# A change to a kernel

A Trainium2 kernel in Tile. Each change is traced through the code before it is run; then its result is given, and at the end why.

## The inputs

From the reference program:

~~~python
D_MODEL = 2048
BATCH = 1
SEQ = 256
DEPTH = 2
N_A_LAYERS = DEPTH // 2
N_B_LAYERS = DEPTH - N_A_LAYERS
BLK = 128
ROPE_THETA = 500000.0
NORM_EPS = 1e-6
A_HEAD_DIM = 128
A_HEADS = D_MODEL // A_HEAD_DIM
A_ROT_DIM = A_HEAD_DIM // 4
A_GROUPS = ((128, 1), (512, 4), (2048, 16))
N_A_GROUPS = len(A_GROUPS)
A_GROUP_WIDTH = A_HEADS * A_HEAD_DIM
B_HEADS = D_MODEL // 128
B_NOPE_DIM = 128
B_ROPE_DIM = 64
B_V_DIM = 128
B_Q_LORA = 512
B_KV_LORA = 512
FFN_HIDDEN = -(-(8 * D_MODEL) // (3 * 256)) * 256
kernel_name = 'yoco_dilated_mla_hybrid'
_drawn_inputs = setup_inputs
def setup_inputs(seed: int = 0) -> dict:
    key = jax.random.key(seed)
    ks = jax.random.split(key, 16)
    def w(k, shape, fan_in):
        return jax.random.normal(k, shape, jnp.float32) * fan_in ** -0.5
    def gain(k, shape):
        return 1.0 + 0.02 * jax.random.normal(k, shape, jnp.float32)
    a_cols = N_A_GROUPS * 3 * A_GROUP_WIDTH
    return {
        'x': jax.random.normal(ks[0], (BATCH, SEQ, D_MODEL), jnp.float32),
        'attn_norm_g': gain(ks[1], (DEPTH, D_MODEL)),
        'ffn_norm_g': gain(ks[2], (DEPTH, D_MODEL)),
        'a_w_qkv': w(ks[3], (N_A_LAYERS, D_MODEL, a_cols), D_MODEL),
        'a_w_o': w(ks[4], (N_A_LAYERS, A_GROUP_WIDTH, D_MODEL), A_GROUP_WIDTH),
        'kv_norm_g': gain(ks[5], (D_MODEL,)),
        'b_w_kv_a': w(ks[6], (D_MODEL, B_KV_LORA + B_ROPE_DIM), D_MODEL),
        'b_kv_a_norm_g': gain(ks[7], (B_KV_LORA,)),
        'b_w_kv_b': w(ks[8], (B_KV_LORA, B_HEADS * (B_NOPE_DIM + B_V_DIM)), B_KV_LORA),
        'b_w_q_a': w(ks[9], (N_B_LAYERS, D_MODEL, B_Q_LORA), D_MODEL),
        'b_q_a_norm_g': gain(ks[10], (N_B_LAYERS, B_Q_LORA)),
        'b_w_q_b': w(ks[11], (N_B_LAYERS, B_Q_LORA, B_HEADS * (B_NOPE_DIM + B_ROPE_DIM)), B_Q_LORA),
        'b_w_o': w(ks[12], (N_B_LAYERS, B_HEADS * B_V_DIM, D_MODEL), B_HEADS * B_V_DIM),
        'ffn_w_gu': w(ks[13], (DEPTH, D_MODEL, 2 * FFN_HIDDEN), D_MODEL),
        'ffn_w_down': w(ks[14], (DEPTH, FFN_HIDDEN, D_MODEL), FFN_HIDDEN),
        'final_norm_g': gain(ks[15], (D_MODEL,)),
    }
def setup_inputs(seed=0):
    import zlib
    import numpy as np
    out = dict(_drawn_inputs(seed))
    spreads = {}
    factors = {'attn_norm_g': 6.712,
     'ffn_norm_g': 2.72,
     'kv_norm_g': 8.0,
     'b_kv_a_norm_g': 8.0,
     'b_q_a_norm_g': 8.0,
     'final_norm_g': 2.747}
    for name, (base, spread) in spreads.items():
        noise = np.random.default_rng([zlib.crc32(name.encode()), seed]).standard_normal(out[name].shape)
        drawn = base * np.exp(spread * noise) if base else spread * noise
        out[name] = __import__('jax').numpy.asarray(drawn.astype(out[name].dtype))
    for name, factor in factors.items():
        out[name] = (out[name] * factor).astype(out[name].dtype)
    return out
~~~

## The kernel

This version passes the check below.

~~~python
import math
from contextlib import ExitStack
import numpy as np
import concourse.bass as bass
import concourse.tile as tile
from concourse import mybir
from concourse._compat import with_exitstack
F32 = mybir.dt.float32
F32R = mybir.dt.float32r
I32 = mybir.dt.int32
AF = mybir.ActivationFunctionType
ALU = mybir.AluOpType
AX = mybir.AxisListType
P = 128
S = 256
NT = S // P
D = 2048
KD = D // P
HEADS = 16
A_GROUPS = ((128, 1), (512, 4), (2048, 16))
NG = len(A_GROUPS)
A_ROT = 32
THETA = 500000.0
EPS = 1e-6
LORA = 512
KL = LORA // P
ROPE = 64
NOPE = 128
QH = NOPE + ROPE
FF = 5632
KF = FF // P
NEG = -1e30
LAG_S, LAG_V = 2, 3
WARM = 10
FFN_PARTS = ((0, 16), (16, 16), (32, 12))
C_ID, C_MB, C_CB, C_SB = 0, 128, 512, 768
C_M0, C_M1, C_M2, C_CA, C_SA, C_END = 1024, 1536, 1792, 2048, 2304, 2560
SEVEN = (2, 4, 6)
SEVEN_A = (3, 6)
def shape_constants():
    c = np.zeros((P, C_END), np.float32)
    c[:, C_ID:C_ID + P] = np.eye(P, dtype=np.float32)
    def allowed(q, k, window, dil):
        dist = q - k
        return (dist >= 0) & (dist <= window) & (dist % dil == 0)
    def put(at, blocks):
        m = np.concatenate([allowed(q[:, None], k[None, :], w, d) for q, k, w, d in blocks], axis=1)
        c[:, at:at + m.shape[1]] = np.where(m, np.float32(0.0), np.float32(NEG))
    i = np.arange(P)
    par = (2 * i, 2 * i + 1)
    order = np.concatenate(par)
    put(C_M0, [(q, order, *A_GROUPS[0]) for q in par])
    put(C_M1, [(q, q, *A_GROUPS[1]) for q in par])
    put(C_M2, [(q, q, *A_GROUPS[2]) for q in par])
    put(C_MB, [(i, i, S, 1), (i + P, np.arange(S), S, 1)])
    def angles(dim):
        f = np.float32(THETA) ** (-np.arange(0, dim, 2, dtype=np.float32) / np.float32(dim))
        a = np.arange(S, dtype=np.float32)[:, None] * f.astype(np.float32)[None, :]
        return np.cos(a).T.astype(np.float32), np.sin(a).T.astype(np.float32)
    ca, sa = (t[:, order] for t in angles(A_ROT))
    c[:A_ROT, C_CA:C_CA + S] = np.concatenate([ca, ca], axis=0)
    c[:A_ROT, C_SA:C_SA + S] = np.concatenate([-sa, sa], axis=0)
    cb, sb = angles(ROPE)
    c[:, C_CB:C_CB + S] = np.concatenate([cb, cb, cb, cb], axis=0)
    c[:, C_SB:C_SB + S] = np.concatenate([-sb, sb, -sb, sb], axis=0)
    return c
class WeightStream:
    def __init__(self, nc, raw_pool, hl_pool, units, raw_bufs, ahead):
        self.nc, self.raw_pool, self.hl_pool, self.units = nc, raw_pool, hl_pool, units
        self.raw_bufs, self.ahead = raw_bufs, ahead
        self.raws, self.parts, self.sum_tiles = {}, {}, None
        self.n_raw = self.n_split = self.at = 0
    def load(self, upto):
        while self.n_raw < min(upto, len(self.units)):
            ap, _, form = self.units[self.n_raw]
            t = self.raw_pool.tile([P, 2048], F32, tag="raw", name="raw", bufs=self.raw_bufs)
            if form in ("eight", "seven"):
                v = t.rearrange("p (k n c) -> p k n c", n=2, c=512)
                for n in range(2):
                    self.nc.sync.dma_start(out=v[:, :, 1 - n, :], in_=ap[n])
                self.raws[self.n_raw] = t
                self.n_raw += 1
                continue
            _, nk, ncol = ap.shape
            v = t[:, :nk * ncol].rearrange("p (k c) -> p k c", c=ncol)
            self.nc.sync.dma_start(out=v, in_=ap)
            self.raws[self.n_raw] = v
            self.n_raw += 1
    def pieces(self, raw, hi, lo, form, gain):
        _, nk, ncol = raw.shape
        if form == "heads":
            for a, b, at in ((0, NOPE, 0), (NOPE, QH, 2 * NOPE)):
                src = raw.rearrange("p k (h e) -> p k h e", h=2)[:, :, :, a:b]
                dst = [t[:, :, at:at + 2 * (b - a)].rearrange("p k (h e) -> p k h e", h=2) for t in (hi, lo)]
                for hh in range(2):
                    yield src[:, :, hh, :], dst[0][:, :, hh, :], dst[1][:, :, hh, :], None
        elif gain is None:
            flat = lambda t: t.rearrange("p k c -> p (k c)")
            n = nk // 2
            for ks in (slice(0, n), slice(n, nk)):
                yield flat(raw[:, ks]), flat(hi[:, ks]), flat(lo[:, ks]), None
        else:
            for k in range(nk):
                src, dst = raw[:, k, :], [hi[:, k, :], lo[:, k, :]]
                if form == "dup":
                    src = src.unsqueeze(1).broadcast_to([P, 2, ncol])
                    dst = [t.rearrange("p (o c) -> p o c", o=2) for t in dst]
                yield src, dst[0], dst[1], gain[:, k:k + 1]
    def split(self, upto):
        nc = self.nc
        while self.n_split < min(upto, len(self.units)):
            self.load(self.n_split + 1)
            raw = self.raws.pop(self.n_split)
            _, gain, form = self.units[self.n_split]
            if form in ("eight", "seven"):
                self.parts[self.n_split] = self.split_blocks(raw, form)
                self.n_split += 1
                continue
            _, nk, ncol = raw.shape
            if form == "dup":
                ncol *= 2
            hi = self.hl_pool.tile([P, 2048], F32R, tag="hi", name="hi", bufs=self.ahead + 1)
            lo = self.hl_pool.tile([P, 2048], F32R, tag="lo", name="lo", bufs=self.ahead + 1)
            view = lambda t: t[:, :nk * ncol].rearrange("p (k c) -> p k c", c=ncol)
            hi, lo = view(hi), view(lo)
            for src, h, l, g in self.pieces(raw, hi, lo, form, gain):
                if g is None:
                    nc.scalar.copy(out=h, in_=src)
                    nc.vector.tensor_tensor(out=l, in0=src, in1=h.bitcast(F32), op=ALU.subtract)
                else:
                    nc.scalar.activation(out=h, in_=src, func=AF.Copy, scale=g)
                    nc.vector.scalar_tensor_tensor(out=l, in0=src, scalar=g, in1=h.bitcast(F32),
                                                   op0=ALU.mult, op1=ALU.subtract)
            self.parts[self.n_split] = (hi, lo)
            self.n_split += 1
    def halve(self, hi, lo, src):
        self.nc.scalar.copy(out=hi, in_=src)
        self.nc.vector.tensor_tensor(out=lo, in0=src, in1=hi.bitcast(F32), op=ALU.subtract)
    def split_blocks(self, raw, form):
        hi, lo = [self.hl_pool.tile([P, 2048], F32R, tag=n, name=n, bufs=self.ahead + 1) for n in ("hi", "lo")]
        blk = lambda t, i: t[:, i * 512:(i + 1) * 512]
        if form == "eight":
            for i in (slice(0, 1024), slice(1024, 2048)):
                self.halve(hi[:, i], lo[:, i], raw[:, i])
            return hi, lo
        i = slice(512, 2048)
        self.halve(hi[:, i], lo[:, i], raw[:, i])
        th, tl = self.sum_tiles()
        b12, b11, b22, b21 = [blk(raw, j) for j in range(4)]
        tt = self.nc.vector.tensor_tensor
        tt(out=b22, in0=b22, in1=b12, op=ALU.subtract)
        tt(out=b12, in0=b12, in1=b11, op=ALU.subtract)
        tt(out=b11, in0=b11, in1=b22, op=ALU.add)
        tt(out=b21, in0=b21, in1=b11, op=ALU.subtract)
        for i in (slice(0, 1024), slice(1024, 2048)):
            self.halve(th[:, i], tl[:, i], raw[:, i])
        return hi, lo, th, tl
    def remaining(self):
        return len(self.units) - self.at
    def next(self):
        self.split(self.at + self.ahead + 1)
        self.load(self.n_split + self.raw_bufs)
        got = self.parts.pop(self.at)
        self.at += 1
        return got
class Later:
    def __init__(self):
        self.now, self.items = 0, []
    def put(self, tiles, fn):
        self.items.append((self.now + tiles, fn))
    def tick(self):
        self.now += 1
        due = [fn for at, fn in self.items if at <= self.now]
        self.items = [i for i in self.items if i[0] > self.now]
        for fn in due:
            fn()
@with_exitstack
def kernel_body(ctx, tc, consts, x, attn_norm_g, ffn_norm_g, a_w_qkv, a_w_o, kv_norm_g,
                       b_w_kv_a, b_kv_a_norm_g, b_w_kv_b, b_w_q_a, b_q_a_norm_g, b_w_q_b, b_w_o,
                       ffn_w_gu, ffn_w_down, final_norm_g, out):
    nc = tc.nc
    mm = nc.tensor.matmul
    cpool = ctx.enter_context(tc.tile_pool(name="cpool", bufs=1))
    bigs = [ctx.enter_context(tc.tile_pool(name="big0", bufs=1))]
    rawp = ctx.enter_context(tc.tile_pool(name="rawp", bufs=3))
    hlp = ctx.enter_context(tc.tile_pool(name="hlp", bufs=3))
    small = ctx.enter_context(tc.tile_pool(name="small", bufs=2))
    tmp = ctx.enter_context(tc.tile_pool(name="tmp", bufs=2))
    ps_acc = ctx.enter_context(tc.tile_pool(name="ps_acc", bufs=2, space=bass.MemoryType.PSUM))
    ps_one = ctx.enter_context(tc.tile_pool(name="ps_one", bufs=4, space=bass.MemoryType.PSUM))
    def acc_tile():
        return ps_acc.tile([P, 2, 512], F32, tag="acc", name="acc")
    def bank():
        return ps_one.tile([P, 512], F32, tag="bank", name="bank")
    stage_a = ExitStack()
    a_pool = stage_a.enter_context(tc.tile_pool(name="stage_a", bufs=1))
    def big_tile(i, shape, dtype, name):
        return bigs[i].tile(shape, dtype, tag="big", name=name)
    ones = cpool.tile([P, P], F32, name="ones")
    nc.vector.memset(ones, 1.0)
    idle = bank()
    for _ in range(WARM):
        mm(out=idle[:, :P], lhsT=ones, rhs=ones, start=True, stop=True)
    ident = cpool.tile([P, P], F32, name="ident")
    nc.sync.dma_start(out=ident, in_=consts[:, C_ID:C_ID + P])
    def gain_cols(vec, name):
        n = vec.shape[0] // P
        row = tmp.tile([P, 2, S], F32, tag="t1", name=name + "_row")[:n, 0, :P]
        nc.scalar.dma_start(out=row, in_=vec.rearrange("(k p) -> k p", p=P))
        cols = cpool.tile([P, n], F32, name=name)
        def turn():
            ps = bank()
            nc.tensor.transpose(out=ps[:, :n], in_=row, identity=ident[:n, :n])
            nc.vector.tensor_copy(out=cols, in_=ps[:, :n])
        return cols, turn
    g_attn, turn_attn = gain_cols(attn_norm_g.rearrange("l d -> (l d)"), "g_attn")
    g_attn0, g_attn1 = g_attn[:, :KD], g_attn[:, KD:]
    rest = [ffn_norm_g.rearrange("l d -> (l d)"), kv_norm_g, b_kv_a_norm_g, b_q_a_norm_g[0]]
    n_rest = [v.shape[0] // P for v in rest]
    g_rest = cpool.tile([P, sum(n_rest)], F32, name="g_rest")
    cuts = [sum(n_rest[:i]) for i in range(len(rest) + 1)]
    g_ffn, g_kv, g_c, g_q = [g_rest[:, a:b] for a, b in zip(cuts, cuts[1:])]
    def load_rest():
        nc.sync.dma_start(out=cst_a[0], in_=consts[:, C_M0:])
        nc.sync.dma_start(out=cst, in_=consts[:, C_MB:C_M0])
        row = cpool.tile([sum(n_rest), P], F32, name="g_row")
        for v, a, b in zip(rest, cuts, cuts[1:]):
            nc.sync.dma_start(out=row[a:b, :], in_=v.rearrange("(k p) -> k p", p=P))
        def turn():
            n = sum(n_rest)
            ps = bank()
            nc.tensor.transpose(out=ps[:, :n], in_=row, identity=ident[:n, :n])
            nc.vector.tensor_copy(out=g_rest, in_=ps[:, :n])
        later.put(4, turn)
    units = []
    def add_unit(w, k0, nk, c0, ncol, gain=None, form=None):
        v = w.rearrange("(k p) c -> p k c", p=P)
        units.append((v[:, k0:k0 + nk, c0:c0 + ncol], None if gain is None else gain[:, k0:k0 + nk], form))
    wq = a_w_qkv[0]
    def qkv_col(g, which, head):
        return ((g * 3 + which) * HEADS + head) * P
    def paired(w, kp, at):
        v = w.rearrange("(k p) c -> p k c", p=P)
        return [v[:, 2 * kp:2 * kp + 2, b:b + 512] for b in at]
    for quad in range(HEADS // 4):
        if quad > 0:
            at = [qkv_col(g, 2, quad * 4) for g in range(2)]
            for kp in range(KD // 2):
                units.append((paired(wq, kp, at), None, "seven" if kp in SEVEN_A else "eight"))
        for g in range(NG) if quad == 0 else (2,):
            k = 0
            for nk in (2, 2, 4, 4, 4) if quad == g == 0 else (4, 4, 4, 4):
                add_unit(wq, k, nk, qkv_col(g, 2, quad * 4), 512)
                k += nk
        for pair in range(2):
            for g in range(NG):
                for which in range(2):
                    for k in range(0, KD, 8):
                        add_unit(wq, k, 8, qkv_col(g, which, quad * 4 + pair * 2), 256)
    def units_o(w):
        for c in range(0, D, 512):
            for k in range(0, HEADS, 4):
                add_unit(w, k, 4, c, 512)
    def units_ffn(layer):
        for k0, n in FFN_PARTS:
            for j in range(k0, k0 + n, 4):
                for kp in range(KD // 2):
                    units.append((paired(ffn_w_gu[layer], kp, (j * P, FF + j * P)), None,
                                  "seven" if j > 0 and kp in SEVEN else "eight"))
            for c in range(0, D, 512):
                for k in range(k0, k0 + n, 4):
                    add_unit(ffn_w_down[layer], k, 4, c, 512)
    units_o(a_w_o[0])
    units_ffn(0)
    for k in range(0, KD, 4):
        add_unit(b_w_q_a[0], k, 4, 0, 512, g_attn1)
    for k in range(0, KD, 4):
        add_unit(b_w_kv_a, k, 4, 0, 512, g_kv)
    for k in range(0, KD, 8):
        add_unit(b_w_kv_a, k, 8, LORA, ROPE, g_kv, form="dup")
    for hp in range(HEADS // 2):
        add_unit(b_w_kv_b, 0, KL, hp * 512, 512)
        add_unit(b_w_q_b[0], 0, KL, hp * 2 * QH, 2 * QH, form="heads")
    units_o(b_w_o[0])
    units_ffn(1)
    ws = WeightStream(nc, rawp, hlp, units, raw_bufs=3, ahead=2)
    later = Later()
    xt = a_pool.tile([P, NT, D], F32, name="xt")
    oT_f = xt.rearrange("p t (h s) -> p (t h) s", s=S)
    sums_a = [a_pool.tile([P, 2048], F32R, name=n) for n in ("th_a", "tl_a")]
    ws.sum_tiles = lambda: sums_a
    xv = x[0].rearrange("(p t) d -> p t d", t=NT)
    X_CHUNKS = ((0, 256), (256, 256), (512, 512), (1024, 512), (1536, 512))
    for i, (c0, w) in enumerate(X_CHUNKS):
        nc.sync.dma_start(out=xt[:, :, c0:c0 + w], in_=xv[:, :, c0:c0 + w])
        ws.load(i + 1)
    cst, cst_a = cpool.tile([P, C_M0 - C_MB], F32, name="cst"), []
    later.put(3, load_rest)
    def con(at, n, rows=P):
        t, base = (cst, C_MB) if at < C_M0 else (cst_a[0], C_M0)
        return t[:rows, at - base:at - base + n]
    cos_b, sin_b = con(C_CB, S), con(C_SB, S)
    mhalf = cpool.tile([P, NT], F32, name="mhalf")
    nc.vector.memset(mhalf, -0.5)
    def put_split(dst_hi, dst_lo, src, scale=None):
        if scale is None:
            nc.scalar.copy(out=dst_hi, in_=src)
            nc.vector.tensor_tensor(out=dst_lo, in0=src, in1=dst_hi.bitcast(F32), op=ALU.subtract)
        else:
            nc.scalar.activation(out=dst_hi, in_=src, func=AF.Copy, scale=scale)
            nc.vector.scalar_tensor_tensor(out=dst_lo, in0=src, scalar=scale, in1=dst_hi.bitcast(F32),
                                           op0=ALU.mult, op1=ALU.subtract)
    def squares(src, total, on_vector=False):
        n = src.shape[-1]
        junk = tmp.tile([P, 2, S], F32, tag="t1", name="junk")
        junk = junk.rearrange("p a b -> p (a b)")[:, :n]
        if on_vector:
            nc.vector.tensor_tensor_reduce(out=junk, in0=src, in1=src, scale=1.0, scalar=0.0,
                                           op0=ALU.mult, op1=ALU.add, accum_out=total)
        else:
            nc.scalar.activation(out=junk, in_=src, func=AF.Square, accum_out=total)
    def transposed(srcs, dstT, k0, gain):
        n = srcs[0].shape[-1] // P
        for j in range(0, n, 2):
            ps = bank()
            for jj in range(2):
                for t in range(NT):
                    nc.tensor.transpose(out=ps[:, jj * S + t * P:jj * S + (t + 1) * P],
                                        in_=srcs[t][:, (j + jj) * P:(j + jj + 1) * P], identity=ident)
            if gain is None:
                pv = ps.rearrange("p (k t) -> p k t", t=S)
                ks = slice(k0 + j, k0 + j + 2)
                put_split(dstT[:, ks, 0:S], dstT[:, ks, S:2 * S], pv)
            else:
                for jj in range(2):
                    k = k0 + j + jj
                    put_split(dstT[:, k, 0:S], dstT[:, k, S:2 * S], ps[:, jj * S:(jj + 1) * S], gain[:, k:k + 1])
    def rsqrt_mean(ssq, n, dst):
        v = small.tile([P, NT], F32, name="rsq_v", tag="rsq_v")[:, :ssq.shape[-1]]
        nc.vector.tensor_scalar(out=v, in0=ssq, scalar1=1.0 / n, scalar2=EPS, op0=ALU.mult, op1=ALU.add)
        nc.gpsimd.tensor_tensor(out=dst, in0=v, in1=mhalf[:, :ssq.shape[-1]], op=ALU.pow)
    def token_scale(ssq, name):
        s = small.tile([P, NT], F32, name="ssum", tag="ssum")
        nc.vector.reduce_sum(out=s, in_=ssq, axis=AX.X)
        r = small.tile([P, NT], F32, name=name, tag=name, bufs=2)
        rsqrt_mean(s, D, r)
        return r
    def across(r, name):
        dg = tmp.tile([P, S], F32, tag="diag", name="diag", bufs=1)
        for t in range(NT):
            nc.vector.tensor_scalar(out=dg[:, t * P:(t + 1) * P], in0=ident, scalar1=r[:, t:t + 1],
                                    scalar2=None, op0=ALU.mult)
        ps = bank()
        mm(out=ps[:, :S], lhsT=ones, rhs=dg, start=True, stop=True)
        R = small.tile([P, S], F32, name=name, tag=name, bufs=1)
        nc.vector.tensor_copy(out=R, in_=ps[:, :S])
        return R
    def times_row(dst, R, n):
        nc.vector.tensor_tensor(out=dst, in0=dst, in1=R.unsqueeze(1).broadcast_to([P, n, S]), op=ALU.mult)
    def w_stationary(acc, hi, lo, xT, k0, first, last, cols):
        nk = hi.shape[1]
        for i, sl in enumerate(cols):
            for kk in range(nk):
                mm(out=acc[:, i, :], lhsT=sl(hi, kk), rhs=xT[:, k0 + kk, :], start=first and kk == 0, stop=False)
        for i, sl in enumerate(cols):
            for kk in range(nk):
                mm(out=acc[:, i, 0:S], lhsT=sl(lo, kk), rhs=xT[:, k0 + kk, 0:S], start=False,
                   stop=last and kk == nk - 1)
    def col(i, n=P):
        return lambda t, kk: t[:, kk, i * n:(i + 1) * n]
    def x_stationary(acc, hi, lo, xT, k0, first, last, rhs=None, ncol=512, ts=range(NT)):
        rhs = rhs or (lambda t, kk: t[:, kk, :])
        nk = hi.shape[1]
        for kk in range(nk):
            k = k0 + kk
            for t in ts:
                st, sp = first and kk == 0, last and kk == nk - 1
                xh = xT[:, k, t * P:(t + 1) * P]
                xl = xT[:, k, S + t * P:S + (t + 1) * P]
                mm(out=acc[:, t, :ncol], lhsT=xh, rhs=rhs(hi, kk), start=st, stop=False)
                mm(out=acc[:, t, :ncol], lhsT=xh, rhs=rhs(lo, kk), start=False, stop=False)
                mm(out=acc[:, t, :ncol], lhsT=xl, rhs=rhs(hi, kk), start=False, stop=sp)
    def product(stationary, xT, K, **kw):
        acc = acc_tile()
        k = 0
        while k < K:
            hi, lo = ws.next()
            nk = hi.shape[1]
            stationary(acc, hi, lo, xT, k, k == 0, k + nk == K, **kw)
            later.tick()
            k += nk
        return acc
    def power_of_two(rstd):
        r2, rem = [small.tile([P, NT], F32, tag=m, name=m) for m in ("r2", "rem")]
        nc.vector.tensor_scalar(out=r2.bitcast(I32), in0=rstd.bitcast(I32), scalar1=0x7F800000,
                                scalar2=None, op0=ALU.bitwise_and)
        nc.vector.tensor_scalar(out=rem.bitcast(I32), in0=rstd.bitcast(I32), scalar1=0x007FFFFF,
                                scalar2=0x3F800000, op0=ALU.bitwise_and, op1=ALU.bitwise_or)
        return r2, rem
    def scaled(xT, kp, R):
        x2 = xT[:, 2 * kp:2 * kp + 2, :].rearrange("p k (h s) -> p k h s", s=S)
        by = R.unsqueeze(1).unsqueeze(1).broadcast_to([P, 2, 2, S])
        nc.vector.tensor_tensor(out=x2, in0=x2.bitcast(F32), in1=by, op=ALU.mult)
    def sums(xT, kp, d):
        x2 = xT[:, 2 * kp:2 * kp + 2, :].bitcast(F32)
        f = tmp.tile([P, 2, S], F32, tag="t1", name="f")
        nc.vector.tensor_tensor(out=f, in0=x2[:, :, 0:S], in1=x2[:, :, S:2 * S], op=ALU.add)
        (a11, a21), (a12, a22) = [[f[:, k, t * P:(t + 1) * P] for t in range(NT)] for k in range(2)]
        g = tmp.tile([P, 4, P], F32, tag="t1", name="g")
        for i, x_, y_, op in ((0, a21, a22, ALU.add), (1, g[:, 0], a11, ALU.subtract),
                              (2, a11, a21, ALU.subtract), (3, a12, g[:, 1], ALU.subtract)):
            nc.vector.tensor_tensor(out=g[:, i], in0=x_, in1=y_, op=op)
        put_split(d[:, 0], d[:, 1], g)
    def mixed(xT, seven, forms, left, right, u2_tile):
        la, ra = acc_tile(), acc_tile()
        pb = None
        def mul(out, x, w, i, st, sp):
            (xh, xl), (wh, wl) = x, [t[:, i * 512:(i + 1) * 512] for t in w]
            mm(out=out, lhsT=xh, rhs=wh, start=st, stop=False)
            mm(out=out, lhsT=xh, rhs=wl, start=False, stop=False)
            mm(out=out, lhsT=xl, rhs=wh, start=False, stop=sp)
        for kp in range(KD // 2):
            w = ws.next()
            x = lambda t, kk: [xT[:, 2 * kp + kk, o + t * P:o + (t + 1) * P] for o in (0, S)]
            if kp in seven:
                i = seven.index(kp)
                st, sp = i == 0, i == len(seven) - 1
                if st:
                    pb = [bank() for _ in range(4)]
                y = lambda j: [forms[:, i, h, j, :] for h in range(2)]
                mul(pb[0], x(0, 0), w[:2], 1, st, sp)
                mul(la[:, 0], x(0, 1), w[:2], 3, False, False)
                mul(ra[:, 0], y(3), w[:2], 2, False, False)
                mul(la[:, 1], x(1, 1), w[2:], 3, False, False)
                mul(pb[1], y(0), w[2:], 0, st, sp)
                mul(pb[2], y(1), w[2:], 1, st, sp)
                mul(pb[3], y(2), w[2:], 2, st, sp)
            else:
                st, sp = kp == 0, kp == KD // 2 - 1
                for acc, n in ((la, 1), (ra, 0)):
                    for t in range(NT):
                        mul(acc[:, t], x(t, 0), w, n, st, False)
                        mul(acc[:, t], x(t, 1), w, n + 2, False, sp)
            later.tick()
            if seven and kp == seven[-1]:
                u2 = u2_tile()
                nc.scalar.copy(out=left[:, 0], in_=pb[0])
                for o, x_, y_ in ((u2, pb[2], left[:, 0]), (left[:, 1], pb[3], u2),
                                  (right[:, 0], pb[1], u2), (right[:, 1], pb[1], left[:, 1])):
                    nc.vector.tensor_tensor(out=o, in0=x_, in1=y_, op=ALU.add)
        if not seven:
            return la, ra
        for acc, d in ((la, left), (ra, right)):
            nc.vector.tensor_tensor(out=d, in0=acc, in1=d, op=ALU.add)
        return left, right
    def halves(acc, n, dst):
        t1 = tmp.tile([P, 2, S], F32, tag="t1", name="t1")
        nc.scalar.copy(out=t1[:, :n, :], in_=acc[:, :n, S:2 * S])
        nc.vector.tensor_tensor(out=dst, in0=acc[:, :n, 0:S], in1=t1[:, :n, :], op=ALU.add)
    def masked(dst, ps, mk, mx):
        nc.vector.tensor_tensor_reduce(out=dst, in0=ps, in1=mk, scale=1.0, scalar=-3e38,
                                       op0=ALU.add, op1=ALU.max, accum_out=mx)
    def softmax(parts, m, scale, nscale):
        nb = small.tile([P, NT], F32, tag="sm_nb", name="sm_nb")
        if isinstance(scale, float):
            nc.vector.tensor_scalar(out=nb, in0=m, scalar1=nscale, scalar2=None, op0=ALU.mult)
            by = lambda t: scale
        else:
            nc.vector.tensor_tensor(out=nb, in0=m, in1=nscale, op=ALU.mult)
            by = lambda t: scale[:, t:t + 1]
        rs = small.tile([P, NT], F32, tag="sm_rs", name="sm_rs")
        ri = small.tile([P, NT], F32, tag="sm_ri", name="sm_ri")
        for t in range(NT):
            nc.scalar.activation(out=parts[t], in_=parts[t], func=AF.Exp, bias=nb[:, t:t + 1],
                                 scale=by(t), accum_out=rs[:, t:t + 1])
        nc.vector.reciprocal(out=ri, in_=rs)
        for t in range(NT):
            nc.vector.tensor_scalar(out=parts[t], in0=parts[t], scalar1=ri[:, t:t + 1],
                                    scalar2=None, op0=ALU.mult)
    def keys_first(blocks, pool):
        ps = bank()
        n = len(blocks) * P
        for i, b in enumerate(blocks):
            nc.tensor.transpose(out=ps[:, i * P:(i + 1) * P], in_=b, identity=ident)
        pt = pool.tile([P, 512], F32, tag="pt", name="pt", bufs=2)
        nc.any.tensor_copy(out=pt[:, :n], in_=ps[:, :n])
        return pt
    ssq_x = small.tile([P, NT, len(X_CHUNKS)], F32, name="ssq_x", tag="ssq_x", bufs=1)
    xT = big_tile(0, [P, KD, 2 * S], F32R, "xT_a")
    turn_attn()
    for i, (c0, w) in enumerate(X_CHUNKS):
        src = [xt[:, t, c0:c0 + w] for t in range(NT)]
        transposed(src, xT, c0 // P, g_attn0)
    for i, (c0, w) in enumerate(X_CHUNKS):
        for t in range(NT):
            squares(xt[:, t, c0:c0 + w], ssq_x[:, t, i:i + 1], on_vector=i < 2)
    rstd = token_scale(ssq_x, "rstd")
    r2_a, rem_a = power_of_two(rstd)
    row_a = {}
    later.put(6, lambda: row_a.update(R=across(r2_a, "R")))
    sc = small.tile([P, NT], F32, name="sc", tag="sc", bufs=1)
    nc.vector.tensor_scalar(out=sc, in0=rem_a, scalar1=P ** -0.5, scalar2=None, op0=ALU.mult)
    nsc = small.tile([P, NT], F32, name="nsc", tag="nsc", bufs=1)
    nc.vector.tensor_scalar(out=nsc, in0=rem_a, scalar1=-(P ** -0.5), scalar2=None, op0=ALU.mult)
    swap = [(i + 16) % 32 for i in range(32)]
    with tc.tile_pool(name="attn_a", bufs=2) as ap:
        cst_a.append(ap.tile([P, C_END - C_M0], F32, name="cst_a", bufs=1))
        cos_a, sin_a = con(C_CA, S, A_ROT), con(C_SA, S, A_ROT)
        forms_a = ap.tile([P, len(SEVEN_A), 2, 4, P], F32R, name="forms_a", bufs=1)
        for kp in range(KD // 2):
            later.put(7 + kp // 2, lambda kp=kp: scaled(xT, kp, row_a["R"]))
        later.put(11, lambda: row_a.update(R=across(rem_a, "R")))
        for i, kp in enumerate(SEVEN_A):
            later.put(12 + i, lambda i=i, kp=kp: sums(xT, kp, forms_a[:, i]))
        def rope_a(t):
            sw = ap.tile([A_ROT, 2, S], F32, tag="sw", name="sw", bufs=1)
            nc.vector.stream_shuffle(sw, t[:A_ROT], swap)
            bc = lambda r: r.unsqueeze(1).broadcast_to([A_ROT, 2, S])
            nc.vector.tensor_tensor(out=sw, in0=sw, in1=bc(sin_a), op=ALU.mult)
            nc.vector.tensor_tensor(out=t[:A_ROT], in0=t[:A_ROT], in1=bc(cos_a), op=ALU.mult)
            nc.vector.tensor_tensor(out=t[:A_ROT], in0=t[:A_ROT], in1=sw, op=ALU.add)
        def scores_a(g, q, kt, st):
            if g == 0:
                st["sm"] = [ap.tile([P, NT, 512], F32, tag="sm", name="sm", bufs=3) for _ in range(2)]
                st["mx"] = [small.tile([P, NT, NG], F32, tag="mx", name="mx", bufs=4) for _ in range(2)]
            for hh in range(2):
                ps = bank()
                for t in range(NT):
                    qt = slice(t * P, (t + 1) * P)
                    ks, n, o, mk = ((slice(0, S), S, 0, C_M0), (qt, P, S, C_M1), (qt, P, S + P, C_M2))[g]
                    mm(out=ps[:, t * n:(t + 1) * n], lhsT=q[:, hh, qt], rhs=kt[:, hh, ks], start=True, stop=True)
                    masked(st["sm"][hh][:, t, o:o + n], ps[:, t * n:(t + 1) * n], con(mk + t * n, n),
                           st["mx"][hh][:, t, g:g + 1])
            if g == NG - 1:
                for hh in range(2):
                    m = small.tile([P, NT], F32, tag="sm_m", name="sm_m")
                    nc.vector.reduce_max(out=m, in_=st["mx"][hh], axis=AX.X)
                    softmax([st["sm"][hh][:, t, :] for t in range(NT)], m, sc, nsc)
        def values_a(head, sm, vs):
            hs = slice(head % 4 * P, (head % 4 + 1) * P)
            p0 = keys_first([sm[:, t, a * P:(a + 1) * P] for a in range(NT) for t in range(NT)], ap)
            p12 = keys_first([sm[:, t, o:o + P] for o in (S, S + P) for t in range(NT)], ap)
            ot = bank()
            for a in range(NT):
                mm(out=ot[:, :S], lhsT=vs[0][:, a, hs], rhs=p0[:, a * S:(a + 1) * S], start=a == 0, stop=False)
            for g in (1, 2):
                for t in range(NT):
                    o = (g - 1) * S + t * P
                    mm(out=ot[:, t * P:(t + 1) * P], lhsT=vs[g][:, t, hs], rhs=p12[:, o:o + P], start=False,
                       stop=(g, t) == (2, NT - 1))
            back = lambda d: d.rearrange("p (i t) -> p t i", t=NT)
            src = ot[:, :S].rearrange("p (t i) -> p t i", t=NT)
            if head < HEADS - 2:
                nc.scalar.copy(out=back(oT_f[:, head, :]), in_=src)
            else:
                put_split(back(oT[:, head, 0:S]), back(oT[:, head, S:2 * S]), src)
        def output_parts(h0, h1):
            put_split(oT[:, h0:h1, 0:S], oT[:, h0:h1, S:2 * S], oT_f[:, h0:h1, :])
        for quad in range(HEADS // 4):
            vs = [ap.tile([P, NT, 512], F32, tag=f"v{g}", name=f"v{g}", bufs=1) for g in range(NG)]
            def put_v(v, acc, by):
                for t in range(NT):
                    nc.scalar.activation(out=v[:, t, :], in_=acc[:, t, :], func=AF.Copy, scale=by[:, t:t + 1])
            if quad > 0:
                mixed(xT, SEVEN_A, forms_a, vs[0], vs[1],
                      lambda: tmp.tile([P, 2, S], F32, tag="t1", name="u2").rearrange("p a b -> p (a b)"))
                for v in vs[:2]:
                    put_v(v, v, rem_a)
            for g in range(NG) if quad == 0 else (2,):
                put_v(vs[g], product(x_stationary, xT, KD), rem_a if quad > 0 or g == 2 else rstd)
            for pair in range(2):
                st = {}
                for g in range(NG):
                    qk = []
                    for which in range(2):
                        if (quad, pair, g, which) == (HEADS // 4 - 1, 1, NG - 1, 1):
                            oT = xT
                            for h0 in (0, 4):
                                later.put(1, lambda h0=h0: output_parts(h0, h0 + 4))
                            for h0, h1 in ((8, 12), (12, HEADS - 2)):
                                later.put(2, lambda h0=h0, h1=h1: output_parts(h0, h1))
                        acc = product(w_stationary, xT, KD, cols=(col(0), col(1)))
                        t = ap.tile([P, 2, S], F32, tag=f"qk{which}", name=f"qk{which}")
                        halves(acc, 2, t)
                        if which == 1:
                            times_row(t, row_a["R"], 2)
                        rope_a(t)
                        qk.append(t)
                    later.put(LAG_S, lambda g=g, qk=qk, st=st: scores_a(g, *qk, st))
                for hh in range(2):
                    later.put(LAG_V, lambda head=quad * 4 + pair * 2 + hh, hh=hh, st=st, vs=vs:
                              values_a(head, st["sm"][hh], vs))
        acc_o = product(x_stationary, oT, HEADS)
        assert not later.items
    stage_a.close()
    bigs.append(ctx.enter_context(tc.tile_pool(name="big1", bufs=1)))
    hpool = ctx.enter_context(tc.tile_pool(name="hpool", bufs=1))
    h = hpool.tile([P, NT, D], F32, name="h")
    nc.sync.dma_start(out=h, in_=x[0].rearrange("(t p) d -> p t d", p=P))
    def chunk(t, c):
        return h[:, t, c * 512:(c + 1) * 512]
    def out_projection(acc, oT, gain, name, buf):
        xT = big_tile(buf, [P, KD, 2 * S], F32R, name)
        ssq = small.tile([P, NT, 4], F32, name="ssq_o", tag="ssq4")
        for c in range(4):
            if c > 0:
                acc = product(x_stationary, oT, HEADS)
            cs = slice(c * 512, (c + 1) * 512)
            nc.vector.tensor_tensor(out=h[:, :, cs], in0=acc, in1=h[:, :, cs], op=ALU.add)
            for t in range(NT):
                squares(chunk(t, c), ssq[:, t, c:c + 1])
            later.put(1, lambda c=c: transposed([chunk(t, c) for t in range(NT)], xT, 4 * c, gain))
        return xT, token_scale(ssq, "rstd")
    def ffn(xT, rstd, finish, buf):
        with tc.tile_pool(name="ffn", bufs=1) as fp:
            ws.sum_tiles = lambda: [fp.tile([P, 2048], F32R, tag=n, name=n) for n in ("th", "tl")]
            r2, rem = power_of_two(rstd)
            row = {}
            later.put(1, lambda: row.update(R=across(r2, "R")))
            forms = fp.tile([P, len(SEVEN), 2, 4, P], F32R, name="forms")
            def prepared(kp):
                scaled(xT, kp, row["R"])
                if kp in SEVEN:
                    sums(xT, kp, forms[:, SEVEN.index(kp)])
            for part, (k0, n) in enumerate(FFN_PARTS):
                last = part == len(FFN_PARTS) - 1
                hT = big_tile(buf, [P, 16, 2 * S], F32R, "hT")
                for j in range(0, n, 4):
                    gate, up = [fp.tile([P, NT, 512], F32, tag=m, name=m) for m in ("gate", "up")]
                    first = k0 + j == 0
                    if first:
                        for kp in range(KD // 2):
                            later.put(kp + 3, lambda kp=kp: prepared(kp))
                    g, u = mixed(xT, () if first else SEVEN, forms, gate, up,
                                 lambda: fp.tile([P, 512], F32, tag="u2", name="u2"))
                    sc_ = rstd if first else rem
                    for t in range(NT):
                        nc.scalar.activation(out=gate[:, t], in_=g[:, t], func=AF.Silu, scale=sc_[:, t:t + 1])
                    for t in range(NT):
                        nc.vector.scalar_tensor_tensor(out=up[:, t], in0=u[:, t], scalar=sc_[:, t:t + 1],
                                                       in1=gate[:, t], op0=ALU.mult, op1=ALU.mult)
                    later.put(1, lambda j=j, up=up, hT=hT:
                              transposed([up[:, t, :] for t in range(NT)], hT, j, None))
                def add(acc, c, t):
                    nc.vector.tensor_tensor(out=chunk(t, c), in0=acc[:, t, :], in1=chunk(t, c), op=ALU.add)
                    if last:
                        finish(c, t)
                for c in range(4):
                    if ws.remaining() > n // 4:
                        acc = product(x_stationary, hT, n)
                        for t in range(NT):
                            add(acc, c, t)
                    else:
                        accs = [acc_tile() for _ in range(NT)]
                        tiles = [ws.next() for _ in range(n // 4)]
                        for t in range(NT):
                            for i, (hi, lo) in enumerate(tiles):
                                x_stationary(accs[t], hi, lo, hT, 4 * i, i == 0, i == len(tiles) - 1, ts=(t,))
                            add(accs[t], c, t)
    xT, rstd = out_projection(acc_o, oT, g_ffn[:, :KD], "xT_f0", 1)
    nxt = {}
    def finish0(c, t):
        if (c, t) == (0, 0):
            nxt["xT"] = big_tile(1, [P, KD, 2 * S], F32R, "xT_b")
            nxt["ssq"] = small.tile([P, NT, 4], F32, name="ssq_b", tag="ssq4")
        squares(chunk(t, c), nxt["ssq"][:, t, c:c + 1])
        if t == NT - 1:
            later.put(1, lambda: transposed([chunk(u, c) for u in range(NT)], nxt["xT"], 4 * c, None))
    ffn(xT, rstd, finish0, 0)
    xT = nxt["xT"]
    rstd = token_scale(nxt["ssq"], "rstd")
    row = {}
    later.put(1, lambda: row.update(R=across(rstd, "R")))
    ccT = big_tile(0, [P, 2 * KL, 2 * S], F32R, "ccT")
    rstd2 = small.tile([P, NT], F32, name="rstd2", tag="rstd2", bufs=1)
    nc.vector.tensor_tensor(out=rstd2, in0=rstd, in1=rstd, op=ALU.mult)
    with tc.tile_pool(name="attn_b", bufs=2) as bp:
        def rope_b(dst, t):
            sw = bp.tile([P, S], F32, tag="swb", name="swb", bufs=1)
            for a, b in ((0, 32), (32, 0), (64, 96), (96, 64)):
                nc.vector.tensor_copy(out=sw[a:a + 32, :], in_=t[b:b + 32, :])
            nc.vector.tensor_tensor(out=sw, in0=sw, in1=sin_b, op=ALU.mult)
            nc.vector.tensor_tensor(out=t, in0=t, in1=cos_b, op=ALU.mult)
            for d, rows in dst:
                nc.vector.tensor_tensor(out=d[rows], in0=t[rows], in1=sw[rows], op=ALU.add)
        def latent(at, gain, lag):
            acc = product(x_stationary, xT, KD)
            s2 = small.tile([P, NT], F32, name="ssq_c", tag="ssq_c")
            for t in range(NT):
                squares(acc[:, t, :], s2[:, t:t + 1])
            nc.vector.tensor_tensor(out=s2, in0=s2, in1=rstd2, op=ALU.mult)
            f = small.tile([P, NT], F32, name="f_c", tag="f_c")
            rsqrt_mean(s2, LORA, f)
            nc.vector.tensor_tensor(out=f, in0=f, in1=rstd, op=ALU.mult)
            cc = []
            for t in range(NT):
                c = bp.tile([P, 2, S], F32, tag="vb", name="cc").rearrange("p a b -> p (a b)")
                nc.scalar.activation(out=c, in_=acc[:, t, :], func=AF.Copy, scale=f[:, t:t + 1])
                cc.append(c)
            later.put(lag, lambda: transposed(cc, ccT[:, at:at + KL, :], 0, gain))
        latent(KL, g_q, 1)
        latent(0, g_c, 1)
        acc = product(w_stationary, xT, KD, cols=(col(0),))
        kpe_raw = bp.tile([P, S], F32, tag="pe", name="kpe_raw")
        halves(acc, 1, kpe_raw.unsqueeze(1))
        times_row(kpe_raw.unsqueeze(1), row["R"], 1)
        kpe = bp.tile([P, S], F32, tag="kpe", name="kpe", bufs=1)
        rope_b(((kpe, slice(0, P)),), kpe_raw)
        scale = QH ** -0.5
        qz = [[bp.tile([P, S], F32, tag=f"qz{b}{hh}", name=f"qz{b}{hh}", bufs=1) for hh in range(2)]
              for b in range(2)]
        for b in range(2):
            nc.vector.memset(qz[b][0][ROPE:, :], 0.0)
            nc.vector.memset(qz[b][1][:ROPE, :], 0.0)
        def scores_b(q, z, kn, st):
            for hh in range(2):
                ps = bank()
                sm = bp.tile([P, 384], F32, tag="smb", name="smb", bufs=3)
                mx = small.tile([P, NT], F32, tag="mxb", name="mxb", bufs=4)
                parts = []
                for t, (a, b) in enumerate(((0, P), (P, 384))):
                    qs, ks = slice(t * P, (t + 1) * P), slice(0, b - a)
                    mm(out=ps[:, a:b], lhsT=q[:, hh, qs], rhs=kn[:, hh, ks], start=True, stop=False)
                    mm(out=ps[:, a:b], lhsT=z[hh][:, qs], rhs=kpe[:, ks], start=False, stop=True)
                    masked(sm[:, a:b], ps[:, a:b], con(C_MB + a, b - a), mx[:, t:t + 1])
                    parts.append(sm[:, a:b])
                softmax(parts, mx, scale, -scale)
                st.append(sm)
        def values_b(head, sm, v):
            hs = slice(head % 2 * P, (head % 2 + 1) * P)
            pt = keys_first([sm[:, a:a + P] for a in (0, P, 2 * P)], bp)
            ot = bank()
            mm(out=ot[:, :S], lhsT=v[:, 0, hs], rhs=pt[:, :S], start=True, stop=False)
            mm(out=ot[:, P:S], lhsT=v[:, 1, hs], rhs=pt[:, S:384], start=False, stop=True)
            put_split(oT[:, head, 0:S], oT[:, head, S:2 * S], ot[:, :S])
        oT = None
        for hp in range(HEADS // 2):
            hi, lo = ws.next()
            acc = acc_tile()
            w_stationary(acc, hi, lo, ccT, 0, True, True, (col(0), col(2)))
            acc_v = acc_tile()
            x_stationary(acc_v, hi, lo, ccT, 0, True, True, ncol=S,
                         rhs=lambda t, kk: t[:, kk, :].rearrange("p (h e) -> p h e", h=2)[:, :, P:])
            later.tick()
            kn = bp.tile([P, 2, S], F32, tag="kn", name="kn")
            halves(acc, 2, kn)
            v = bp.tile([P, NT, S], F32, tag="vb", name="vb")
            nc.scalar.copy(out=v, in_=acc_v[:, :, :S])
            hi, lo = ws.next()
            acc = acc_tile()
            w_stationary(acc, hi, lo, ccT[:, KL:, :], 0, True, True, (col(0), col(1)))
            acc_p = acc_tile()
            w_stationary(acc_p, hi, lo, ccT[:, KL:, :], 0, True, True, (col(2),))
            later.tick()
            if oT is None:
                oT = big_tile(1, [P, HEADS, 2 * S], F32R, "oT_b")
            q = bp.tile([P, 2, S], F32, tag="qn", name="qn")
            halves(acc, 2, q)
            qpe = bp.tile([P, S], F32, tag="pe", name="qpe")
            halves(acc_p, 1, qpe.unsqueeze(1))
            z = qz[hp % 2]
            rope_b(((z[0], slice(0, ROPE)), (z[1], slice(ROPE, P))), qpe)
            st = []
            later.put(1, lambda q=q, z=z, kn=kn, st=st: scores_b(q, z, kn, st))
            for hh in range(2):
                later.put(2, lambda head=hp * 2 + hh, hh=hh, st=st, v=v: values_b(head, st[hh], v))
        acc_o = product(x_stationary, oT, HEADS)
        assert not later.items
    xT, rstd = out_projection(acc_o, oT, g_ffn[:, KD:], "xT_f1", 0)
    ssq_f = small.tile([P, NT, 4], F32, name="ssq_f", tag="ssq4")
    ov = out[0].rearrange("(t p) d -> p t d", p=P)
    fin = {}
    def finish1(c, t):
        if (c, t) == (0, 0):
            fin["g"] = big_tile(0, [P, D], F32, "gfin")
            nc.sync.dma_start(out=fin["g"], in_=final_norm_g.unsqueeze(0).broadcast_to([P, D]))
        squares(chunk(t, c), ssq_f[:, t, c:c + 1])
        g = [fin["g"][:, i * 512:(i + 1) * 512] for i in range(4)]
        if c < 3:
            nc.vector.tensor_tensor(out=chunk(t, c), in0=chunk(t, c), in1=g[c], op=ALU.mult)
            return
        s = small.tile([P, 1], F32, name="ssum_f", tag="ssum_f")
        nc.vector.reduce_sum(out=s, in_=ssq_f[:, t, :], axis=AX.X)
        r = small.tile([P, 1], F32, name="rstd_f", tag="rstd_f")
        rsqrt_mean(s, D, r)
        for i in (0, 1, 2, 3):
            piece = chunk(t, i)
            if i == 3:
                nc.vector.scalar_tensor_tensor(out=piece, in0=piece, scalar=r, in1=g[i],
                                               op0=ALU.mult, op1=ALU.mult)
            elif i == 1:
                nc.scalar.activation(out=piece, in_=piece, func=AF.Copy, scale=r)
            else:
                nc.vector.tensor_scalar(out=piece, in0=piece, scalar1=r, scalar2=None, op0=ALU.mult)
            (nc.sync, nc.scalar)[i % 2].dma_start(out=ov[:, t, i * 512:(i + 1) * 512], in_=piece)
    ffn(xT, rstd, finish1, 1)
_INS = ['x', 'attn_norm_g', 'ffn_norm_g', 'a_w_qkv', 'a_w_o', 'kv_norm_g', 'b_w_kv_a', 'b_kv_a_norm_g',
        'b_w_kv_b', 'b_w_q_a', 'b_q_a_norm_g', 'b_w_q_b', 'b_w_o', 'ffn_w_gu', 'ffn_w_down', 'final_norm_g']
_OUTS = [((1, S, D), 'float32')]
def kernel(**inputs):
    import numpy as _np
    import concourse.bacc as _bacc
    import concourse.tile as _tile
    from concourse import mybir as _mybir
    from concourse.bass_utils import run_bass_kernel_spmd as _run
    nc = _bacc.Bacc("TRN2", target_bir_lowering=False, num_devices=1)
    arrays, args = {}, []
    every = {"consts": shape_constants(), **{n: inputs[n] for n in _INS}}
    for name, value in every.items():
        a = _np.ascontiguousarray(value)
        arrays[f"in_{name}_dram"] = a
        args.append(nc.dram_tensor(f"in_{name}_dram", a.shape, _mybir.dt.from_np(a.dtype), kind="ExternalInput").ap())
    for i, (shape, dtype) in enumerate(_OUTS):
        dt = _mybir.dt.from_np(_np.dtype(dtype))
        args.append(nc.dram_tensor(f"out_{i}_dram", shape, dt, kind="ExternalOutput").ap())
    with _tile.TileContext(nc) as tc:
        kernel_body(tc, *args)
    r = _run(nc, [arrays], core_ids=[0])
    got = tuple(r.results[0][f"out_{i}_dram"] for i in range(len(_OUTS)))
    return got[0]
~~~

## The check

Each version is built for the chip and then run in the instruction-level simulator with its race detector on. The run must end, and the outputs must be finite and agree with the reference within bounds. A version can fail by a data race, a semaphore race, a deadlock, NaN or inf, wrong values, a read of memory that it has not written, or a refusal by the build. The simulator fills memory that was never written with NaN and refuses most reads of bytes that still belong to an earlier tile. Tile gives a tile its slot at its first write; tiles of one tag take their slots in the order in which the code first writes them, while other ready work may be reordered; a deadlock over slots is found when the kernel is built.

## Change 1, to the kernel above

~~~diff
--- before.py
+++ after.py
@@ -36,7 +36,7 @@
 C_ID, C_MB, C_CB, C_SB = 0, 128, 512, 768
 C_M0, C_M1, C_M2, C_CA, C_SA, C_END = 1024, 1536, 1792, 2048, 2304, 2560
 SEVEN = (2, 4, 6)
-SEVEN_A = (3, 6)
+SEVEN_A = (4, 6)
 def shape_constants():
     c = np.zeros((P, C_END), np.float32)
     c[:, C_ID:C_ID + P] = np.eye(P, dtype=np.float32)
@@ -287,8 +287,7 @@
     later = Later()
     xt = a_pool.tile([P, NT, D], F32, name="xt")
     oT_f = xt.rearrange("p t (h s) -> p (t h) s", s=S)
-    sums_a = [a_pool.tile([P, 2048], F32R, name=n) for n in ("th_a", "tl_a")]
-    ws.sum_tiles = lambda: sums_a
+    ws.sum_tiles = lambda: [a_pool.tile([P, 2048], F32R, tag=n, name=n) for n in ("th", "tl")]
     xv = x[0].rearrange("(p t) d -> p t d", t=NT)
     X_CHUNKS = ((0, 256), (256, 256), (512, 512), (1024, 512), (1536, 512))
     for i, (c0, w) in enumerate(X_CHUNKS):
~~~

### Trace

1. The hunks.
 - `SEVEN_A = (4, 6)`: moves the first seven-product block of stage A from kp 3 to kp 4. It touches the forms of weight units in quads 1 to 3, `forms_a`, and the span of the four `pb` banks.
 - `ws.sum_tiles` now makes fresh tiles, tags `th` and `tl`, [128, 2048] F32R, from `a_pool` (bufs=1) on each call. It replaces two fixed tiles, `sums_a`.

2. Do unit forms and consumers agree? The producer uses `"seven" if kp in SEVEN_A`, the consumer `mixed(xT, SEVEN_A, ...)` with `kp in seven`. For kp 4 and 6 `w` has four tiles, and `w[2:]` is (th, tl); for the other kp it has two. `forms_a` has `len(SEVEN_A)` = 2 entries, filled by `enumerate(SEVEN_A)` and read by `seven.index(kp)`. They agree.

3. Are `forms_a` entries taken from a scaled xT? `scaled` runs at tick `7 + kp // 2`: kp 4 at 9, kp 6 at 10, kp 7 at 10. `row_a` changes to rem_a at 11. `sums` runs at 12 for kp 4 and 13 for kp 6. Quad 0's V products alone give 5+4+4 = 13 ticks, so both forms are written long before quad 1 reads them.

4. Accumulation flags. kp 0 is not in seven, so `la` and `ra` start there (`st = kp == 0`); kp 7 is not either and closes them. At kp 4 i = 0, so st is true for the `pb` banks; at kp 6 i = 1, sp. `la[:, 0]` gets False, False in between. Each `pb` is a bank of its own, so no start clears another group's bits.

5. Could `pb` starve a deferred function of banks? `ps_one` has bufs=4 and `pb` holds all four from kp 4 to the copies after kp 6. Work pending on entry to `mixed` at quad 1: `scores_a` with LAG_S 2 and `values_a` with LAG_V 3. Ticks follow kp 0, 1, 2, so scores trace at kp 1 and values at kp 2. At kp 3, 4, 5, 6 nothing is due. The banks are taken after all those users in code order, one trip later than before.

6. Lookahead. `next` does `self.split(self.at + self.ahead + 1)` with ahead=2. At the call for kp 2, unit kp 4 is split and writes tile A of `th`/`tl`. At the call for kp 4, unit kp 6 is split, before the code of kp 4's matmuls that read A. With kp 3 and 6 the second split came at the call for kp 4, after kp 3's matmuls. With one fixed tile a distance of two would overwrite kp 4's sums before their use. Here the second hunk matters: each call returns a new tile, and `parts` keeps A under kp 4 and B under kp 6, so the matmuls name A.

7. Does B, sharing one slot with A, wait in a circle? B's first write, `self.halve(th[:, i], ...)`, waits for A's release, that is, for kp 4's matmuls. Those need hi/lo of kp 4, already written; `forms_a[:, 0]`; xT; `la` and `ra`, held since kp 0; and `pb` banks, freed by copies of `values_a` traced earlier. None needs B or anything after it. Unit 6's hi/lo use the slots of unit 3 (bufs 3), whose matmuls precede kp 4's. Raw 6 is loaded already. PE can therefore run kp 4 while ACT and DVE wait at B. B is then read at kp 6; kp 5's split pair was finished before B.

8. The same spacing appears in the FFN: `SEVEN = (2, 4, 6)` with `fp.tile(..., tag=n, name=n)` in a bufs=1 pool and the same `ahead`; its release chain has the same shape: mul of kp 2 frees the tile for unit 4. The slot argument in step 7 stands on its own, though.

9. Lifetime of `a_pool`. Are tiles requested after `stage_a.close()`? The units after the last quad are `units_o`, form None, then FFN j = 0, all "eight". `ffn` resets `ws.sum_tiles` before j = 4's seven units. The last stage A request is quad 3, kp 6. No late request.

10. Space and bytes. Two tiles of 8 KiB per partition in `a_pool`, as before, beside `xt` at 16 KiB. Both column halves of `th` and `tl` are written before any matmul reads them. Dtype F32R and the operands are unchanged.

11. Weighing: the riskiest access is unit 6's write of `th` before kp 4's reads are traced. It is closed by the per-call `a_pool.tile([P, 2048], F32R, tag=n, name=n)`, whose release waits for A's matmuls, with no backward need. Numerically, the same number of blocks takes the seven-product path. The forecast is a pass.

Verdict before the run: it passes the check (chance of passing: 92 in 100).

### Result

The version passed the check. It also gave the right result on a Trainium2 chip.

## Why change 1 passed

A near version deadlocked:

~~~text
DeadlockException: Deadlock detected!
Tile bank_2077 (needed by I-2078, InstMatmult from kernel.py::484) is waiting for a slot of tag 'bank' (without tag= or offset=, a tile's tag is its name) of pool 'ps_one' (bufs=4); all of that tag's slots are held by bank_2052, bank_2053, bank_2054, bank_2055.
Tile v0_1928 (needed by I-2250, InstTensorCopy from kernel.py::447) is waiting for a slot of tag 'v0' (without tag= or offset=, a tile's tag is its name) of pool 'attn_a' (bufs=1); all of that tag's slots are held by v0_238.
[cut]
~~~

From that version to this one:

~~~diff
--- before.py
+++ after.py
@@ -37,5 +37,5 @@
 C_M0, C_M1, C_M2, C_CA, C_SA, C_END = 1024, 1536, 1792, 2048, 2304, 2560
 SEVEN = (2, 4, 6)
-SEVEN_A = (2, 4, 6)
+SEVEN_A = (4, 6)
 def shape_constants():
     c = np.zeros((P, C_END), np.float32)
@@ -288,6 +288,5 @@
     xt = a_pool.tile([P, NT, D], F32, name="xt")
     oT_f = xt.rearrange("p t (h s) -> p (t h) s", s=S)
-    sums_a = [a_pool.tile([P, 2048], F32R, name=n) for n in ("th_a", "tl_a")]
-    ws.sum_tiles = lambda: sums_a
+    ws.sum_tiles = lambda: [a_pool.tile([P, 2048], F32R, tag=n, name=n) for n in ("th", "tl")]
     xv = x[0].rearrange("(p t) d -> p t d", t=NT)
     X_CHUNKS = ((0, 256), (256, 256), (512, 512), (1024, 512), (1536, 512))
~~~

The easiest place to break is the moment `pb = [bank() for _ in range(4)]` takes all four `ps_one` slots. At quad 1, `later.put(LAG_S, ...)` and `later.put(LAG_V, ...)` leave `scores_a` due after kp 1 and `values_a` due after kp 2.

In the near version `SEVEN_A` begins at 2, so `pb` is written at kp 2, ahead of that trip's `later.tick()`. The message shows the cycle. `bank_2077` waits behind four held banks: `values_a` behind `pb`. `v0_1928` waits for `v0_238`: `nc.scalar.copy(out=left[:, 0], in_=pb[0])` waits for quad 0's `vs[0]`. The line numbers agree: 447 and 484 are 37 apart, as are that copy and the transpose in `keys_first`, which `values_a` calls. That tile is released only after `values_a` reads it, and `pb` only after the copy.

With `SEVEN_A = (4, 6)`, `pb` comes at kp 4, two trips after those readers, and the cycle has no start. The first kernel's `(3, 6)` is safe by one trip.

The spacing of two is covered by the second hunk: unit 6 is split at the call for kp 4, before that trip's matmuls, and a per-call `a_pool.tile` keeps kp 4's sums. With the fixed `sums_a`, the near version would also have multiplied kp 2 by kp 4's sums; not run, since the build stopped first. The rule comes from the code and the message.

The trace in hindsight. The forecast was right. Step 5 decided it: scores after kp 1, values after kp 2, nothing due at kp 3 to 6, so the banks are taken at kp 4 after all their earlier users. It did not spell out the second half of the cycle, the `v0` slot, but its ordering closes that too. Step 6 covers the second hunk: `split(2 + 3)` reaches unit 4 at the call for kp 2, and `split(4 + 3)` reaches unit 6 at the call for kp 4. Ticks 9, 10, 12, 13 and the 5+4+4 = 13 of step 3 recount correctly. The pass settles step 7's doubt whether the one-slot `th`/`tl` tags wait in a circle.

To carry over. When a change moves the trip at which a loop takes every slot of a PSUM tag, count the ticks of the deferred work that needs that tag and also frees the loop's destination tile. When it narrows the spacing of prepared tiles to the lookahead, check that each preparation gets its own tile.
